# A change to a kernel

A Trainium2 kernel in raw Bass. Each change is traced through the code before it is run; then its result is given, and at the end why.

## The inputs

From the reference program:

~~~python
D_MODEL = 1024
BATCH = 1
SEQ = 1024
DEPTH = 2
GRID_W = 64
CTX_LEN = 256
HEAD_DIM = 64
ROPE_THETA = 10000.0
ROPE_PAIRS_PER_AXIS = HEAD_DIM // 4
QBLOCK = 128
WINDOW = 128
A_HEADS = 8
A_KV_HEADS = 2
B_HEADS = 4
B_V_DIM = 2 * HEAD_DIM
C_HEADS = 8
C_KV_HEADS = 2
N_BRANCHES = 3
A_WIDTH = A_HEADS * HEAD_DIM
B_WIDTH = B_HEADS * B_V_DIM
C_WIDTH = C_HEADS * HEAD_DIM
Q_SIZES = (A_HEADS * HEAD_DIM, B_HEADS * 2 * HEAD_DIM, C_HEADS * HEAD_DIM, N_BRANCHES * D_MODEL)
KV_SIZES = (A_KV_HEADS * HEAD_DIM, A_KV_HEADS * HEAD_DIM, B_HEADS * 2 * HEAD_DIM, B_HEADS * B_V_DIM,
            C_KV_HEADS * HEAD_DIM, C_KV_HEADS * HEAD_DIM)
Q_COLS = sum(Q_SIZES)
IN_COLS = Q_COLS + sum(KV_SIZES)
N_GROUPS = 4
EXPERTS_PER_GROUP = 8
N_EXPERTS = N_GROUPS * EXPERTS_PER_GROUP
TOP_K = 2
EXPERT_HIDDEN = D_MODEL // 2
N_MOD = 6
EPS = 1e-6
NEG_INF = -1e30
kernel_name = "hybrid_diffusion_backbone_ctx_prefix"
~~~

The reference program's inputs, by name, type and shape:

~~~text
x: float32 [1, 1024, 1024]
c: float32 [1, 1024]
ctx: float32 [1, 256, 1024]
c_ctx: float32 [1024]
w_ada: float32 [2, 1024, 6144]
b_ada: float32 [2, 6144]
w_in: float32 [2, 1024, 6144]
a_qnorm: float32 [2, 64]
a_knorm: float32 [2, 64]
b_qnorm: float32 [2, 64]
b_knorm: float32 [2, 64]
c_qnorm: float32 [2, 64]
c_knorm: float32 [2, 64]
lambda_q1: float32 [2, 64]
lambda_k1: float32 [2, 64]
lambda_q2: float32 [2, 64]
lambda_k2: float32 [2, 64]
b_subln: float32 [2, 128]
c_sink: float32 [2, 8]
w_branch_a: float32 [2, 512, 1024]
w_branch_b: float32 [2, 512, 1024]
w_branch_c: float32 [2, 512, 1024]
w_out: float32 [2, 1024, 1024]
w_router_group: float32 [2, 1024, 4]
w_router_expert: float32 [2, 1024, 32]
w_exp_gate: float32 [2, 32, 1024, 512]
w_exp_up: float32 [2, 32, 1024, 512]
w_exp_down: float32 [2, 32, 512, 1024]
~~~

## The kernel

This version passes the check below. Parts that the changes do not touch are left out, as marked.

~~~python
from collections import namedtuple
from contextlib import ExitStack
import math
import numpy as np
import concourse.bass as bass
from concourse import mybir
P = 128
F32 = mybir.dt.float32
F32R = mybir.dt.float32r
BF16 = mybir.dt.bfloat16
I32 = mybir.dt.int32
U32 = mybir.dt.uint32
ALU = mybir.AluOpType
ACT = mybir.ActivationFunctionType
AX = mybir.AxisListType
ds = bass.ds
DEPTH, D, SEQ, CTX = 2, 1024, 1024, 256
T = SEQ + CTX
NT, NL = T // P, SEQ // P
KD = D // P
HD = 64
N_MOD = 6
EPS = 1e-6
NEG = -1e30
GRID_W, THETA = 64, 10000.0
A_Q, B_Q, C_Q, GATES = 0, 512, 1024, 1536
A_K, A_V, B_K, B_V, C_K, C_V = 4608, 4736, 4864, 5376, 5888, 6016
HALF = 256
# ... lines 29 to 31 left out
NG, EG, NE, EH = 4, 8, 32, 512
MAX_JOBS = (2 * T // P + NE) // 2 * 2
Y_COLS = 3 * 512
class Event:
    def __init__(self, sem, slots=0, unit=1):
        self.sem, self.slots, self.unit = sem, slots, unit
    def done(self, g):
        return (g + (1 + self.slots)) * self.unit
    def free(self, g):
        return (g + 1) * self.unit
    def credit(self, eng):
        eng.sem_inc(self.sem, self.slots * self.unit)
def later(g, lag):
    return not isinstance(g, int) or g >= lag
def take_waits(eng, taken):
    eng.sem_inc(taken.sem, 1)
class Stage:
# ... lines 49 to 56 left out
    def ps(self, name, shape, ctx=None):
        return (ctx or self.ctx).enter_context(self.nc.psum_tensor(f"{self.name}_{name}", shape, F32))
# ... lines 59 to 64 left out
    def dma(self, name, slots=0):
        return Event(self.sem(name), slots, 16)
# ... lines 67 to 77 left out
def stage_modulation(nc, io, scr):
    GROUPS, STRIPS, RING = DEPTH * N_MOD * D // 2048, 4, 12
    with Stage(nc, "modulation") as st:
# ... lines 81 to 85 left out
        acc = [st.ps(f"mod_acc{b}", [P, 512]) for b in range(2)]
# ... lines 87 to 91 left out
        add = st.event("mod_bias_added")
# ... lines 93 to 155 left out
def stage_project(nc, io, scr, l, nq):
    with Stage(nc, f"project{l}") as st:
        ident = st.sb("ident", [P, P])
        hT = st.sb("hT", [P, 2, KD, T], F32R)
        with ExitStack() as inner:
            project_heads(nc, io, scr, l, nq, st, inner, ident, hT)
def project_heads(nc, io, scr, l, nq, st, inner, ident, hT):
# ... lines 163 to 165 left out
    w_split = [sb(f"w_split{b}", [P, 2, KD, HALF], F32R) for b in range(2)]
    table = sb("rope_table", [P, 6, NL + 1, 2, HD])
    rope = sb("rope", [P, NL + 1, 2, HD])
    gain = sb("gains", [P, 6, HD])
    square = [sb(f"square{b}", [P, HALF]) for b in range(2)]
# ... lines 171 to 177 left out
    stat = sb("head_stat", [P, 2, 4, 4])
# ... lines 179 to 184 left out
    const_in, rows_in = st.dma("ident_loaded"), st.dma("mod_rows_loaded")
# ... lines 186 to 189 left out
    acc = [st.ps(f"proj_acc{b}", [P, 512], inner) for b in range(4)]
    turn = [st.ps(f"turn_acc{b}", [P, 512], inner) for b in range(2)]
# ... lines 192 to 194 left out
    mm, sq, ss, ms, rt, rs = (st.event("projected"), st.event("head_squares"), st.event("head_sums"),
# ... lines 196 to 199 left out
    tr, ev, v_ev = st.event("head_transposed"), st.event("head_staged"), st.event("values_staged")
# ... lines 201 to 239 left out
    with nc.Block() as block:
# ... lines 241 to 310 left out
        def _(act):
# ... lines 312 to 329 left out
            def norm(t):
                b = t % 2
                act.wait_ge(x_in[t % RING].sem, x_in[t % RING].done(t // RING))
                act.activation(x_square[:, :], xh[t % RING][:, :], ACT.Square,
                               accum_out=n_stat[:, b, 0:1]).then_inc(nsq.sem, 1)
                act.wait_ge(nms.sem, nms.done(t))
                act.activation(n_stat[:, b, 2:3], n_stat[:, b, 1:2], ACT.Sqrt).then_inc(nrt.sem, 1)
# ... lines 337 to 382 left out
        def _(dve):
# ... lines 384 to 394 left out
            def norm(t):
                b, x = t % 2, xh[t % RING]
                if t == 0 or t == NL:
                    dve.wait_ge(rows_in.sem, rows_in.done(2 * (t // NL) + 1))
                    dve.tensor_scalar(rows[:, 1, :], rows[:, 1, :], 1.0, None, ALU.add).then_inc(plus1.sem, 1)
                    dve.wait_ge(plus1.sem, plus1.done(t // NL))
                dve.wait_ge(nsq.sem, nsq.done(t))
                dve.tensor_scalar(n_stat[:, b, 1:2], n_stat[:, b, 0:1], 1.0 / D, EPS, ALU.mult, ALU.add
                                  ).then_inc(nms.sem, 1)
                dve.wait_ge(nrt.sem, nrt.done(t))
                dve.reciprocal(n_stat[:, b, 3:4], n_stat[:, b, 2:3]).then_inc(nrs.sem, 1)
                dve.wait_ge(nrs.sem, nrs.done(t))
                dve.scalar_tensor_tensor(out=x[:, :], in0=x[:, :], scalar=n_stat[:, b, 3:4],
                                         in1=rows[:, 1, :], op0=ALU.mult, op1=ALU.mult).then_inc(nsc.sem, 1)
                dve.wait_ge(nsc.sem, nsc.done(t))
                dve.tensor_tensor(x[:, :], x[:, :], rows[:, 0, :], ALU.add).then_inc(nhd.sem, 1)
            def norm_lo(t):
                dve.wait_ge(nhi.sem, nhi.done(t))
                to = hT[:, :, :, t * P:(t + 1) * P]
# ... lines 414 to 572 left out
def attend_gqa(nc, io, scr, l, nq, st, shared, banded, first=None, before_it=None):
# ... lines 574 to 576 left out
    ident, keys, queries, values, probs, probsT, out, stat, scores, acc = (
# ... lines 578 to 581 left out
    qk, mx, nb, ex, tr, ca, cv, pv, sm, rc, yd = (st.event(f"{tag}_{n}") for n in (
        "scores_done", "row_max", "bias_ready", "exp_done", "probs_transposed", "copied_by_act", "copied_by_dve",
        "values_summed", "denominator", "reciprocal", "out_ready"))
    const_in = shared.const_in
# ... lines 586 to 621 left out
    def loads(sp):
        def load(i, b):
# ... lines 624 to 638 left out
            sp.dma_start(values[b][:, :, :], scr["v"].rearrange("(t p) n -> p t n", p=P)[
                :, :, ds(v_col + (i // 2) * HD, HD)]).then_inc(v_in[b].sem, 16)
        def store(i, b):
            sp.wait_ge(yd.sem, yd.done(i * NS + (b + 1) * nq - 1))
            sp.dma_start(scr["y"][0:nq * P, :].rearrange("(t p) n -> p t n", p=P)[
                :, :, ds(y_col + (i * 2 + b) * HD, HD)], out[b][:, :, :]).then_inc(y_out[b].sem, 16)
        return load, store
    def sync_first(sp):
        load, _ = loads(sp)
        if banded:
            sp.dma_start(band[:, :, :], io["k_band"]).then_inc(band_in.sem, 16)
            sp.dma_start(sink[:, :], io["c_sink"][l].partition_broadcast(P)).then_inc(band_in.sem, 16)
# ... lines 651 to 669 left out
    def tensor(pe):
        def transposes(i, s):
# ... lines 672 to 675 left out
            m.then_inc(tr.sem, 1)
# ... lines 677 to 714 left out
        else:
            pe.wait_ge(const_in.sem, const_in.done(0))
# ... lines 717 to 720 left out
    def scalar(act):
        def copy_out(i, s):
            g, b, n = i * NS + s, s % 2, steps[s].by_act
            act.wait_ge(tr.sem, tr.done(g))
# ... lines 725 to 728 left out
        def body(i):
            for s in range(NS):
# ... lines 731 to 735 left out
                if later(g, 2):
                    act.wait_ge(tr.sem, tr.done(g - 2))
# ... lines 738 to 746 left out
    def vector(dve):
        def copy_out(i, s):
# ... lines 749 to 751 left out
            dve.wait_ge(tr.sem, tr.done(g))
# ... lines 753 to 756 left out
        def finish(i, s):
# ... lines 758 to 764 left out
            dve.reciprocal(stat[:, k, 3:4], stat[:, k, total:total + 1]).then_inc(rc.sem, 1)
# ... lines 766 to 773 left out
        def body(i):
            for s in range(NS):
                g, b, k, sx = i * NS + s, s % 2, s % 4, steps[s]
                dve.wait_ge(qk.sem, qk.done(g))
                dve.tensor_reduce(stat[:, k, 0:1], scores[b][:, sx.cols], AX.X, ALU.max).then_inc(mx.sem, 1)
# ... lines 779 to 792 left out
        if banded:
            dve.wait_ge(band_in.sem, band_in.done(1))
            dve.tensor_copy(ident_r[:, :], ident[:, :]).then_inc(const_split.sem, 1)
            dve.tensor_copy(band_r[:, :, :], band[:, :, :]).then_inc(const_split.sem, 1)
            dve.tensor_scalar(neg_sink[:, :], sink[:, :], -1.0, None, ALU.mult).then_inc(const_split.sem, 1)
# ... lines 798 to 805 left out
def attend_b(nc, io, scr, l, nq, st, shared, before_it):
    NH, VD = 4, 2 * HD
    ident = shared.ident
# ... lines 809 to 813 left out
    p1 = [st.sb(f"p1_{b}", [P, T]) for b in range(2)]
# ... lines 815 to 818 left out
    stat = st.sb("b_stat", [P, 2, 12])
    scores, acc = shared.scores, shared.acc
# ... lines 821 to 827 left out
    lm, cf, df, tr, ca, pv, rc, yd = (
# ... lines 829 to 842 left out
    def loads(sp):
        def load_kv(n, par, prev):
            if prev is not None:
                sp.wait_ge(qk[1].sem, qk[1].done(prev * nq + nq - 1))
            for half in range(2):
                for rep in range(2):
                    for c in range(2):
                        sp.dma_start(keys[rep * HD:(rep + 1) * HD, ds(par, 1), c, half, :].rearrange(
                                         "p o n -> p (o n)").bitcast(F32),
                                     scr["qk"][ds(n * 2 + (SLOT_BK + c), 1), half * HD:(half + 1) * HD, :
                                               ].rearrange("o p n -> (o p) n")).then_inc(k_in.sem, 16)
            if prev is not None:
# ... lines 855 to 858 left out
        def load_q(n, half):
            a, b = (0, nq // 2 * P) if half == 0 else (nq // 2 * P, nq * P)
            if not isinstance(n, int) or n > 0:
# ... lines 862 to 870 left out
    def sync_first(sp):
        load_kv, load_q, _ = loads(sp)
        y_out.credit(sp)
        for j, name in enumerate(("lambda_q1", "lambda_q2", "lambda_k1", "lambda_k2")):
            sp.dma_start(lam_in[:, j, :], io[name][l].partition_broadcast(P)).then_inc(lam_ld.sem, 16)
# ... lines 876 to 892 left out
    def tensor(pe):
        def transposes(n, s):
# ... lines 895 to 897 left out
            if not isinstance(g, int) or g < NH * nq - 1:
# ... lines 899 to 901 left out
            for j in range(sx.n):
                m = pe.transpose(scores[1 - b][:, j * P:(j + 1) * P], p0[b][:, j * P:(j + 1) * P], ident[:, :])
            m.then_inc(tr.sem, 1)
        def sum_values(n, s):
# ... lines 906 to 911 left out
            for j, kt in enumerate(sx.tiles):
                v = values[:, ds(n % 2, 1), kt, :].rearrange("p o n -> p (o n)")
                m = pe.matmul(acc[b][:, 0:VD], probsT[b][:, j, :], v, start=(j == 0), stop=(j == sx.n - 1))
# ... lines 915 to 947 left out
    def scalar(act):
        def copy_out(n, s):
            g, b, w = n * nq + s, s % 2, steps[s].n
            act.wait_ge(tr.sem, tr.done(g))
            if later(g, 2):
                act.wait_ge(pv.sem, pv.done(g - 2))
            act.copy(probsT[b][:, 0:w, :], scores[1 - b][:, 0:w * P].rearrange("p (j n) -> p j n", n=P)
                     ).then_inc(ca.sem, 1)
        def exps(n, s, c, to):
            g, k, sx = n * nq + s, s % 2, steps[s]
            act.wait_ge(nb[c].sem, nb[c].done(g))
            act.activation(to[:, 0:sx.n * P], scores[(s + c) % 2][:, sx.cols], ACT.Exp, scale=SCORE_SCALE,
                           bias=stat[:, k, 2 + c:3 + c], accum_out=stat[:, k, 4 + c:5 + c]
                           ).then_inc(ex[c].sem, 1)
        def body(n):
            for s in range(nq):
                g = n * nq + s
                if later(g, 2):
                    act.wait_ge(tr.sem, tr.done(g - 2))
# ... lines 967 to 970 left out
                exps(n, s, 1, p1[s % 2])
# ... lines 972 to 978 left out
    def vector(dve):
        def row_max(n, s, c):
            g, k, sx = n * nq + s, s % 2, steps[s]
            dve.wait_ge(qk[c].sem, qk[c].done(g))
            dve.tensor_reduce(stat[:, k, c:c + 1], scores[(s + c) % 2][:, sx.cols], AX.X, ALU.max).then_inc(mx[c].sem, 1)
            dve.wait_ge(mx[c].sem, mx[c].done(g))
            dve.tensor_scalar(stat[:, k, 2 + c:3 + c], stat[:, k, c:c + 1], -SCORE_SCALE, None, ALU.mult
                              ).then_inc(nb[c].sem, 1)
        def coefficients(n, s):
# ... lines 988 to 990 left out
            dve.reciprocal(stat[:, k, 6:7], stat[:, k, 5:6]).then_inc(cf.sem, 1)
            if later(g, 2):
                dve.wait_ge(yd.sem, yd.done(g - 2))
            dve.reciprocal(stat[:, k, 8:9], stat[:, k, 4:5]).then_inc(cf.sem, 1)
            dve.wait_ge(cf.sem, cf.done(g * 3))
            dve.tensor_scalar(stat[:, k, 7:8], stat[:, k, 4:5], stat[:, k, 6:7], lam[:, 5:6],
                              ALU.mult, ALU.mult).then_inc(cf.sem, 1)
            w = steps[s].n // 2 * P
            dve.wait_ge(cf.sem, cf.done(g * 3 + 2))
            dve.scalar_tensor_tensor(out=p0[k][:, 0:w], in0=p1[k][:, 0:w], scalar=stat[:, k, 7:8],
                                     in1=p0[k][:, 0:w], op0=ALU.mult, op1=ALU.add).then_inc(dd.sem, 1)
        def finish(n, s):
            g, b = n * nq + s, s % 2
            dve.wait_ge(pv.sem, pv.done(g))
            if s == 0:
                dve.wait_ge(y_out.sem, y_out.free(n))
            dve.tensor_scalar(out[:, ds(n % 2, 1), s, :].rearrange("p o n -> p (o n)"), acc[b][:, 0:VD],
                              stat[:, b, 8:9], None, ALU.mult).then_inc(yd.sem, 1)
# ... lines 1009 to 1019 left out
        dve.tensor_tensor(lam_mul[:, :, :], lam_in[:, 0:2, :], lam_in[:, 2:4, :], ALU.mult).then_inc(lm.sem, 1)
        dve.wait_ge(lm.sem, lm.done(0))
        dve.tensor_reduce(lam[:, 0:2], lam_mul[:, :, :], AX.X, ALU.add).then_inc(lm.sem, 1)
        dve.wait_ge(lm.sem, lm.done(2))
        dve.tensor_tensor(lam[:, 4:5], lam[:, 3:4], lam[:, 2:3], ALU.subtract).then_inc(lm.sem, 1)
        dve.wait_ge(lm.sem, lm.done(3))
        dve.tensor_scalar(lam[:, 5:6], lam[:, 4:5], -lambda_init(l), None, ALU.add).then_inc(lm.sem, 1)
        dve.wait_ge(lm.sem, lm.done(4))
        heads(dve, body)
        coefficients(NH - 1, nq - 1)
        finish(NH - 1, nq - 2)
        finish(NH - 1, nq - 1)
    def gpsimd(pool):
        def body(n):
            for s in range(nq):
# ... lines 1035 to 1041 stand in the diff
                                   ).then_inc(df.sem, 1)
        heads(pool, body)
    return Attention(sync_first, sync, sync_last, tensor, scalar, vector, gpsimd, qk, pv, yd, NH * nq - 1, y_out)
def stage_attend(nc, io, scr, l, nq):
    with Stage(nc, f"attend{l}") as st:
        shared = AttentionBuffers(
            st.dma("constants_loaded"), st.sb("ident", [P, P]), [st.sb(f"keys{b}", [P, 2, T], F32R) for b in range(2)],
            [st.sb(f"queries{b}", [P, T], F32R) for b in range(2)], [st.sb(f"values{b}", [P, NT, HD]) for b in range(2)],
            [st.sb(f"probs{b}", [P, T]) for b in range(2)], [st.sb(f"probsT{b}", [P, NT, P]) for b in range(2)],
            [st.sb(f"out{b}", [P, nq, HD]) for b in range(2)], st.sb("stat", [P, 4, 8]),
            [st.ps(f"scores{b}", [P, 1536]) for b in range(2)], [st.ps(f"out_acc{b}", [P, 512]) for b in range(2)])
        a = attend_gqa(nc, io, scr, l, nq, st, shared, False)
        b = attend_b(nc, io, scr, l, nq, st, shared, a)
        c = attend_gqa(nc, io, scr, l, nq, st, shared, True, first=a, before_it=b)
        with nc.Block() as block:
            @block.sync
            def _(sp):
                sp.dma_start(shared.ident[:, :], io["k_ident"]).then_inc(shared.const_in.sem, 16)
# ... lines 1060 to 1083 left out
def stage_merge(nc, io, scr, l, nq):
    KB = 4
    YK = 3 * KB
    KU = KD + KB
    chunks = [(0, 4), (4, 4)] + ([(8, 2)] if nq > NL else [])
    UC = 3 * KD
    with Stage(nc, f"merge{l}") as st:
        ident = st.sb("ident", [P, P])
        hT = st.sb("hT", [P, 2, KD, 512], F32R)
        yT = st.sb("yT", [P, 2, YK, 512], F32R)
        y = [st.sb(f"y{i}", [P, Y_COLS]) for i in range(4)]
        gain = st.sb("subln_gain", [P, 2 * HD])
        square = st.sb("square", [P, 512])
        stat = st.sb("stat", [P, 4, 4])
        w_raw = [st.sb(f"w_raw{b}", [P, KU, P]) for b in range(3)]
        w_split = [st.sb(f"w_split{b}", [P, 2, KU, P], F32R) for b in range(3)]
        gate = [st.sb(f"gate{b}", [P, 512]) for b in range(3)]
        part = st.sb("part", [P, 512])
# ... lines 1102 to 1108 stand in the diff
            "b_squares", "b_sums", "b_mean_squares", "b_roots", "b_rstd", "b_normed", "b_scaled"))
        g1, tr, yh, yl = (st.event(n) for n in ("gain_scaled", "y_transposed", "yT_hi", "yT_lo"))
        wh, wl, mg, mb, sg, pt, sm, mh, ml = (st.event(n) for n in (
            "w_hi", "w_lo", "gate_products", "branch_products", "gate_ready", "gated_branch", "branch_added",
            "m_hi", "m_lo"))
        i_of, n_tiles = [], 0
# ... lines 1115 to 1120 stand in the diff
                body(c, f)
            body(c, KD - 1)
        def unit(c, f, b):
            return (f + c * KD) * 3 + b
        def ahead(c, f, b, n):
            b += n
            f, b = f + b // 3, b % 3
            if isinstance(f, int) and f >= KD:
                c, f = c + 1, f - KD
            return c, f, b
        with nc.Block() as block:
            @block.sync
            def _(sp):
                def load_w(c, f, b):
                    if c < len(chunks):
                        if later(unit(c, f, b), 3):
                            sp.wait_ge(wl.sem, wl.done(unit(c, f, b) - 3))
# ... lines 1138 to 1168 stand in the diff
            def _(act):
                def split(c, f, b):
                    if c < len(chunks):
                        act.wait_ge(w_in[b].sem, w_in[b].done(f + c * KD))
# ... lines 1173 to 1213 stand in the diff
                def split(c, f, b):
                    if c < len(chunks):
# ... lines 1216 to 1253 stand in the diff
                            if not isinstance(f, int) or f + c * KD > 0:
                                dve.wait_ge(ml.sem, ml.done(f + c * KD - 1))
                            dve.tensor_tensor(m_sum[:, 0:w], gate[b][:, 0:w], acc[:, 3 + b, 0:w], ALU.mult
                                              ).then_inc(pt.sem, 1)
                            continue
                        dve.tensor_tensor(part[:, 0:w], gate[b][:, 0:w], acc[:, 3 + b, 0:w], ALU.mult
                                          ).then_inc(pt.sem, 1)
                        dve.wait_ge(pt.sem, pt.done(u))
                        dve.tensor_tensor(m_sum[:, 0:w], m_sum[:, 0:w], part[:, 0:w], ALU.add).then_inc(sm.sem, 1)
                        dve.wait_ge(sm.sem, sm.done((f + c * KD) * 2 + b - 1))
                    dve.wait_ge(mh.sem, mh.done(f + c * KD))
# ... lines 1265 to 1310 stand in the diff
N_SMALL = C_JOB + MAX_JOBS
def stage_experts(nc, io, scr, l, nq, out):
    with Stage(nc, f"experts{l}") as st:
        logits = st.sb("logits", [P, nq, N_ROUTE])
        row_of = st.sb("row_of", [P, 2, nq], I32)
        weight = st.sb("weight", [P, 2, nq])
        jobs = st.sb("jobs", [1, MAX_JOBS], I32)
        more_pairs = st.sb("more_pairs", [1, 1], I32)
        ident = st.sb("ident", [P, P])
        with ExitStack() as inner:
            output_and_route(nc, io, scr, l, nq, st, inner, ident, logits)
        with ExitStack() as weights:
            raw = [st.sb(f"raw_{n}", [P, 2, 2048], F32, weights) for n in ("gate", "up", "down")]
            raw_in = [[st.dma(f"raw_{n}{half}_loaded") for half in range(2)] for n in ("gate", "up", "down")]
            with ExitStack() as inner:
                deal_rows(nc, io, scr, l, nq, st, inner, logits, row_of, weight, jobs, more_pairs, raw, raw_in)
            with ExitStack() as inner:
                run_experts(nc, io, scr, l, nq, st, inner, ident, jobs, more_pairs, raw, raw_in)
        with ExitStack() as inner:
            combine(nc, io, scr, l, nq, st, inner, row_of, weight, out)
def output_and_route(nc, io, scr, l, nq, st, inner, ident, logits):
# ... lines 1332 to 1342 left out
    hT = [sb(f"hT_tile{b}", [P, KD, P]) for b in range(2)]
    square = sb("square", [P, D])
    stat = sb("norm_stat", [P, 2, 4])
    acc = [st.ps(f"out_acc{b}", [P, D], inner) for b in range(2)]
    acc_t = st.ps("hT_acc", [P, D], inner)
    lg = [st.ps(f"logit_acc{b}", [P, 512], inner) for b in range(2)]
    const_in, rows_in = st.dma("router_loaded"), st.dma("mod_rows_loaded")
    w_in = [st.dma(f"w_loaded{b}") for b in range(RAW)]
    m_in, x_in = ([st.dma(f"{n}{b}") for b in range(2)] for n in ("mT_loaded", "x_loaded"))
    x1_out = [st.dma(f"x1_stored{b}") for b in range(2)]
    h_out = [st.pool_dma(f"h2_stored{b}") for b in range(2)]
    wh, wl, mm, gd, ad = (st.event(n) for n in ("w_hi", "w_lo", "out_products", "out_gated", "x1_ready"))
    sq, ms, rt, rs, plus1, sc, hd, tr, cp, lm, lc = (st.event(n) for n in (
# ... lines 1356 to 1363 left out
    with nc.Block() as block:
        @block.sync
        def _(sp):
# ... lines 1367 to 1379 left out
            for k in range(KD):
                if later(k, RAW):
                    sp.wait_ge(wl.sem, wl.done(k - RAW))
# ... lines 1383 to 1385 left out
            sp.dma_start(ident[:, :], io["k_ident"]).then_inc(const_in.sem, 16)
            sp.dma_start(wr[:, :, :], io["w_router"][l]).then_inc(const_in.sem, 16)
# ... lines 1388 to 1405 left out
        def _(act):
            def copy(t, b):
                act.wait_ge(tr.sem, tr.done(t))
                if later(t, 2):
                    act.wait_ge(lm.sem, lm.done(t - 2))
                act.copy(hT[b][:, :, :], acc_t[:, :].rearrange("p (k n) -> p k n", k=KD)).then_inc(cp.sem, 1)
            def body(p, who):
                for b in range(2):
                    t = p * 2 + b
                    if not isinstance(t, int) or t > 0:
                        copy(t - 1, 1 - b)
                    act.wait_ge(ad.sem, ad.done(t))
                    act.dma_start(scr["x1"][ds(t * P, P), :], o[b][:, :]).then_inc(x1_out[b].sem, 16)
                    act.activation(square[:, :], o[b][:, :], ACT.Square,
                                   accum_out=stat[:, b, 0:1]).then_inc(sq.sem, 1)
                    act.wait_ge(ms.sem, ms.done(t))
                    act.activation(stat[:, b, 2:3], stat[:, b, 1:2], ACT.Sqrt).then_inc(rt.sem, 1)
            for k in range(KD):
                act.wait_ge(w_in[k % RAW].sem, w_in[k % RAW].done(k // RAW))
                act.copy(w[:, 0, k, :], w_raw[k % RAW][:, :]).then_inc(wh.sem, 1)
            pairs(act, body)
            copy(nq - 1, 1)
# ... lines 1428 to 1430 left out
        def _(dve):
# ... lines 1432 to 1435 left out
            def body(p, who):
                for b in range(2):
# ... lines 1438 to 1441 left out
                    dve.tensor_tensor(o[b][:, :], acc[b][:, :], gate[:, who, :], ALU.mult).then_inc(gd.sem, 1)
                    dve.wait_ge(gd.sem, gd.done(t))
                    dve.wait_ge(x_in[b].sem, x_in[b].done(p))
                    dve.tensor_tensor(o[b][:, :], o[b][:, :], x[b][:, :], ALU.add).then_inc(ad.sem, 1)
                    dve.wait_ge(sq.sem, sq.done(t))
                    dve.tensor_scalar(stat[:, b, 1:2], stat[:, b, 0:1], 1.0 / D, EPS, ALU.mult, ALU.add
                                      ).then_inc(ms.sem, 1)
                    dve.wait_ge(rt.sem, rt.done(t))
                    dve.reciprocal(stat[:, b, 3:4], stat[:, b, 2:3]).then_inc(rs.sem, 1)
                    dve.wait_ge(rs.sem, rs.done(t))
                    if later(t, 2):
                        dve.wait_ge(tr.sem, tr.done(t - 2))
                    if later(p, 1):
                        dve.wait_ge(h_out[b].sem, h_out[b].done(p - 1))
                    dve.scalar_tensor_tensor(out=h[b][:, :], in0=o[b][:, :], scalar=stat[:, b, 3:4],
                                             in1=scale[:, who, :], op0=ALU.mult, op1=ALU.mult).then_inc(sc.sem, 1)
                    dve.wait_ge(sc.sem, sc.done(t))
                    dve.tensor_tensor(h[b][:, :], h[b][:, :], shift[:, who, :], ALU.add).then_inc(hd.sem, 1)
                    if later(t, 2):
                        take(t - 2, b)
            for k in range(KD):
                dve.wait_ge(wh.sem, wh.done(k))
                dve.tensor_tensor(w[:, 1, k, :], w_raw[k % RAW][:, :], w[:, 0, k, :].bitcast(F32), ALU.subtract
                                  ).then_inc(wl.sem, 1)
            dve.wait_ge(rows_in.sem, rows_in.done(2))
            dve.tensor_scalar(scale[:, :, :], scale[:, :, :], 1.0, None, ALU.add).then_inc(plus1.sem, 1)
# ... lines 1468 to 1472 left out
        def _(pe):
            PASSES = ((0, 0), (0, 1), (1, 0))
            def first_output():
                pe.wait_ge(m_in[0].sem, m_in[0].done(1))
                for k in range(KD):
                    pe.wait_ge(wl.sem, wl.done(k))
                    for hf in range(D // 512):
                        for i, (a, c) in enumerate(PASSES):
                            m = pe.matmul(acc[0][:, hf * 512:(hf + 1) * 512], mT[0][:, a, k, :],
# ... lines 1482 to 1484 left out
            def output(p, b):
# ... lines 1486 to 1489 left out
                for hf in range(D // 512):
                    for i, (a, c) in enumerate(PASSES):
                        for k in range(KD):
                            m = pe.matmul(acc[b][:, hf * 512:(hf + 1) * 512], mT[b][:, a, k, :],
# ... lines 1494 to 1496 left out
            def transposes(t, b):
# ... lines 1498 to 1502 left out
                m.then_inc(tr.sem, 1)
# ... lines 1504 to 1510 left out
            def body(p, who):
                for b in range(2):
# ... lines 1513 to 1517 left out
                    if isinstance(t, int) and t == 1:
                        pe.wait_ge(const_in.sem, const_in.done(1))
# ... lines 1520 to 1532 left out
def deal_rows(nc, io, scr, l, nq, st, inner, logits, row_of, weight, jobs, more_pairs, raw, raw_in):
# ... lines 1534 to 1554 left out
    acc = st.ps("rank_acc", [P, nq + 1, NE], inner)
# ... lines 1556 to 1678 left out
def run_experts(nc, io, scr, l, nq, st, inner, ident, jobs, more_pairs, raw, raw_in):
    def sb(name, shape, dt=F32):
        return st.sb(name, shape, dt, inner)
    HK = EH // P
    GATE, UP, DOWN = range(3)
    PASSES = ((0, 0), (1, 0), (0, 1))
    lo, hi = NE // 2, MAX_JOBS // 2
# ... lines 1686 to 1691 left out
    hT = sb("hiddenT", [P, 2, HK, P], F32R)
# ... lines 1693 to 1720 left out
    with nc.Block() as block:
# ... lines 1722 to 1740 left out
        def _(pool):
# ... lines 1742 to 1754 left out
            def body(i, last):
                for b in range(2):
# ... lines 1757 to 1761 left out
                    pool.tensor_tensor(w[DOWN][:, 1, 1, :], raw[DOWN][:, 1, :], w[DOWN][:, 0, 1, :].bitcast(F32),
                                       ALU.subtract).then_inc(w_lo_pool.sem, 1)
# ... lines 1764 to 1900 left out
def combine(nc, io, scr, l, nq, st, inner, row_of, weight, out):
    SLOTS = 4
# ... lines 1903 to 1907 left out
    y_in = [[st.pool_dma(f"y{c}_gathered{b}") for b in range(SLOTS)] for c in range(2)]
# ... lines 1909 to 1978 left out
def laid_out(inputs):
    cols = [np.asarray(inputs["c"]).reshape(KD, P).T, np.asarray(inputs["c_ctx"]).reshape(KD, P).T]
    w = np.asarray(inputs["w_in"])
    order = [w[:, :, a:a + n] for a, n in ((A_Q, 512), (B_Q, 512), (C_Q, 512), (B_K, 512), (A_K, P), (C_K, P),
# ... lines 1983 to 1991 left out
def build(nc, io, out, upto=99):
    scr = {n: nc.dram_tensor(n, list(s), dt).ap() for n, s, dt in (
        ("mod", (DEPTH, 2, N_MOD * D), F32),
        ("hT", (2, P, KD, T), F32),
        ("qk", (QK_SLOTS, P, T), F32),
        ("v", (T, V_COLS), F32),
        ("y", (T, Y_COLS), F32),
# ... lines 1999 to 2026 left out
    arrays, io = {}, {}
# ... lines 2028 to 2030 left out
        io[name] = nc.dram_tensor(f"in_{name}_dram", a.shape, mybir.dt.from_np(a.dtype), kind="ExternalInput").ap()
# ... lines 2032 to 2035 left out
~~~

## The check

Each version is built for the chip and then run in the instruction-level simulator with its race detector on. The run must end, and the outputs must be finite and agree with the reference within bounds. A version can fail by a data race, a semaphore race, a deadlock, NaN or inf, wrong values, a read of memory that it has not written, or a refusal by the build. The simulator fills memory that was never written with NaN and refuses most reads of bytes that still belong to an earlier tile.

## Change 1, to the kernel above

~~~diff
--- before.py
+++ after.py
@@ -1035,7 +1035,7 @@
                 g, k, a, w = n * nq + s, s % 2, steps[s].n // 2 * P, steps[s].n * P
                 pool.wait_ge(cf.sem, cf.done(g * 3 + 2))
                 take_waits(pool, taken)
-                pool.tensor_scalar(p1[k][:, a:w], p1[k][:, a:w], stat[:, k, 7:8], None, ALU.mult
+                pool.tensor_tensor(p1[k][:, a:w], p1[k][:, a:w], stat[:, k, 7:8].to_broadcast([P, w - a]), ALU.mult
                                    ).then_inc(p1_scaled.sem, 1)
                 pool.wait_ge(p1_scaled.sem, p1_scaled.done(g))
                 pool.tensor_tensor(p0[k][:, a:w], p0[k][:, a:w], p1[k][:, a:w], ALU.add
@@ -1102,7 +1102,10 @@
         m_sum = st.sb("m_sum", [P, 512])
         m_split = st.sb("m_split", [P, 2, 512], F32R)
         acc = st.ps("acc", [P, 6, 512])
-        const_in, h_in, m_out = st.dma("constants_loaded"), st.dma("hT_loaded"), st.dma("mT_stored")
+        turn = [st.ps(f"turn_acc{b}", [P, 512]) for b in range(2)]
+        const_in, m_out = st.dma("constants_loaded"), st.dma("mT_stored")
+        h_in = [st.dma(f"hT_{n}_loaded") for n in ("hi", "lo")]
+        gain_in = st.dma("gain_loaded")
         y_in = [st.dma(f"y_loaded{i}") for i in range(4)]
         w_in = [st.dma(f"w_loaded{b}") for b in range(3)]
         sq, ss, ms, rt, rs, nr, gn = (st.event(n) for n in (
@@ -1115,6 +1118,10 @@
         for _, n in chunks:
             i_of.append(n_tiles)
             n_tiles += n
+        def pieces(c):
+            n = chunks[c][1]
+            order = [(i, j) for i in range(n) for j in (0, 2)] + [(i, 1) for i in range(n)]
+            return [(i_of[c] * 3 + q, i, j) for q, (i, j) in enumerate(order)]
         def units(eng, c, body):
             body(c, 0)
             with eng.Fori(1, KD - 1) as f:
@@ -1138,31 +1145,41 @@
                         sp.dma_start(w_raw[b][:, :, :].rearrange("p k n -> p (k n)"),
                                      io["w_merge"][l][ds(f, 1), b, :, :, :].rearrange("o p k n -> p (o k n)")
                                      ).then_inc(w_in[b].sem, 16)
-                def load_tokens(c):
+                def load_y(c, i):
+                    t = chunks[c][0] + i
+                    sp.dma_start(y[i][:, :], scr["y"][t * P:(t + 1) * P, :]).then_inc(y_in[i].sem, 16)
+                def load_hT(c, half):
                     t0, n = chunks[c]
-                    for i in range(n):
-                        if c > 0:
-                            sp.wait_ge(tr.sem, tr.done(i_of[c - 1] + i))
-                        sp.dma_start(y[i][:, :], scr["y"][(t0 + i) * P:(t0 + i + 1) * P, :]).then_inc(y_in[i].sem, 16)
-                    if c > 0:
-                        sp.wait_ge(mg.sem, mg.done(unit(c, 0, 0) - 1))
-                    for half in range(2):
-                        sp.dma_start(hT[:, half, :, 0:n * P].bitcast(F32),
-                                     scr["hT"][half, :, :, t0 * P:(t0 + n) * P]).then_inc(h_in.sem, 16)
+                    sp.dma_start(hT[:, half, :, 0:n * P].bitcast(F32), scr["hT"][half, :, :, t0 * P:(t0 + n) * P]
+                                 ).then_inc(h_in[half].sem, 16)
                 def body(c, f):
                     t0, n = chunks[c]
                     for b in range(3):
                         load_w(*ahead(c, f, b, 3))
+                    if isinstance(f, int) and f == KD - 1 and c + 1 < len(chunks):
+                        sp.wait_ge(mg.sem, mg.done(unit(c, f, 2)))
+                        for half in range(2):
+                            load_hT(c + 1, half)
                     sp.wait_ge(ml.sem, ml.done(f + c * KD))
                     sp.dma_start(scr["mT"].rearrange("c p k n -> p c k n")[:, :, ds(f, 1), t0 * P:(t0 + n) * P
                                                                               ].rearrange("p c o n -> p c (o n)"),
                                  m_split[:, :, 0:n * P].bitcast(F32)).then_inc(m_out.sem, 16)
+                    if isinstance(f, int) and f == 0 and c + 1 < len(chunks):
+                        sp.wait_ge(tr.sem, tr.done(pieces(c)[-1][0]))
+                        for i in range(chunks[c + 1][1]):
+                            load_y(c + 1, i)
                 sp.dma_start(ident[:, :], io["k_ident"]).then_inc(const_in.sem, 16)
-                sp.dma_start(gain[:, :], io["b_subln"][l].partition_broadcast(P)).then_inc(const_in.sem, 16)
-                for b in range(3):
-                    load_w(0, 0, b)
+                load_y(0, 0)
+                load_w(0, 0, 0)
+                load_hT(0, 0)
+                load_y(0, 1)
+                load_w(0, 0, 1)
+                sp.dma_start(gain[:, :], io["b_subln"][l].partition_broadcast(P)).then_inc(gain_in.sem, 16)
+                load_y(0, 2)
+                load_hT(0, 1)
+                load_y(0, 3)
+                load_w(0, 0, 2)
                 for c in range(len(chunks)):
-                    load_tokens(c)
                     units(sp, c, body)
                 sp.wait_ge(m_out.sem, m_out.done(len(chunks) * KD - 1))
             @block.scalar
@@ -1173,41 +1190,46 @@
                         if later(unit(c, f, b), 3):
                             act.wait_ge(mb.sem, mb.done(unit(c, f, b) - 3))
                         act.copy(w_split[b][:, 0, :, :], w_raw[b][:, :, :]).then_inc(wh.sem, 1)
-                def prepare(c):
-                    for i in range(chunks[c][1]):
-                        n = i_of[c] + i
-                        act.wait_ge(y_in[i].sem, y_in[i].done(c))
-                        if later(n, 1):
-                            act.wait_ge(ss.sem, ss.done(n - 1))
-                        act.activation(square[:, :], y[i][:, 512:1024], ACT.Square).then_inc(sq.sem, 1)
-                        act.wait_ge(ms.sem, ms.done(n))
-                        act.activation(stat[:, 2, :], stat[:, 1, :], ACT.Sqrt).then_inc(rt.sem, 1)
-                        if i:
-                            copy_hi(c, i - 1)
-                    copy_hi(c, chunks[c][1] - 1)
-                def copy_hi(c, i):
+                def norm(c, i):
                     n = i_of[c] + i
-                    act.wait_ge(tr.sem, tr.done(n))
-                    act.copy(yT[:, 0, :, i * P:(i + 1) * P],
-                             acc[:, (n % 2) * 3:(n % 2) * 3 + 3, :].rearrange("p b (j n) -> p (b j) n", n=P)
-                             ).then_inc(yh.sem, 1)
+                    act.wait_ge(y_in[i].sem, y_in[i].done(c))
+                    if later(n, 1):
+                        act.wait_ge(ss.sem, ss.done(n - 1))
+                    act.activation(square[:, :], y[i][:, 512:1024], ACT.Square).then_inc(sq.sem, 1)
+                    act.wait_ge(ms.sem, ms.done(n))
+                    act.activation(stat[:, 2, :], stat[:, 1, :], ACT.Sqrt).then_inc(rt.sem, 1)
+                def round_y(c, number, i, j):
+                    act.wait_ge(tr.sem, tr.done(number))
+                    if c:
+                        act.wait_ge(mb.sem, mb.done(unit(c, 0, 0) - 1))
+                    act.copy(yT[:, 0, j * KB:(j + 1) * KB, i * P:(i + 1) * P],
+                             turn[number % 2][:, :].rearrange("p (j n) -> p j n", n=P)).then_inc(yh.sem, 1)
                 def body(c, f):
                     w = chunks[c][1] * P
                     for b in range(3):
                         u = unit(c, f, b)
+                        if isinstance(f, int) and f == 0 and b < 2:
+                            for piece in pieces(c)[4 * (c == 0) if b == 0 else 6:6 if b == 0 else None]:
+                                round_y(c, *piece)
                         split(*ahead(c, f, b, 2))
                         act.wait_ge(mg.sem, mg.done(u))
                         if later(u, 3):
                             act.wait_ge(pt.sem, pt.done(u - 3))
                         act.activation(gate[b][:, 0:w], acc[:, b, 0:w], ACT.Sigmoid).then_inc(sg.sem, 1)
+                        if isinstance(f, int) and f == KD - 1 and b < 2 and c + 1 < len(chunks):
+                            for i in range(chunks[c + 1][1] // 2):
+                                norm(c + 1, b * (chunks[c + 1][1] // 2) + i)
                     act.wait_ge(sm.sem, sm.done((f + c * KD) * 2 + 1))
                     if not isinstance(f, int) or f + c * KD > 0:
                         act.wait_ge(m_out.sem, m_out.done(f + c * KD - 1))
                     act.copy(m_split[:, 0, 0:w], m_sum[:, 0:w]).then_inc(mh.sem, 1)
                 split(0, 0, 0)
+                for piece in pieces(0)[0:4]:
+                    round_y(0, *piece)
                 split(0, 0, 1)
+                for i in range(chunks[0][1]):
+                    norm(0, i)
                 for c in range(len(chunks)):
-                    prepare(c)
                     units(act, c, body)
             @block.vector
             def _(dve):
@@ -1216,38 +1238,42 @@
                         dve.wait_ge(wh.sem, wh.done(unit(c, f, b)))
                         dve.tensor_tensor(w_split[b][:, 1, :, :], w_raw[b][:, :, :],
                                           w_split[b][:, 0, :, :].bitcast(F32), ALU.subtract).then_inc(wl.sem, 1)
-                def prepare(c):
-                    for i in range(chunks[c][1]):
-                        n = i_of[c] + i
-                        dve.wait_ge(sq.sem, sq.done(n))
-                        dve.tensor_reduce(stat[:, 0, :], square[:, :].rearrange("p (h d) -> p h d", h=4), AX.X,
-                                          ALU.add).then_inc(ss.sem, 1)
-                        dve.wait_ge(ss.sem, ss.done(n))
-                        dve.tensor_scalar(stat[:, 1, :], stat[:, 0, :], 1.0 / (2 * HD), EPS, ALU.mult, ALU.add
-                                          ).then_inc(ms.sem, 1)
-                        dve.wait_ge(rt.sem, rt.done(n))
-                        dve.reciprocal(stat[:, 3, :], stat[:, 2, :]).then_inc(rs.sem, 1)
-                        dve.wait_ge(rs.sem, rs.done(n))
-                        yb = y[i][:, 512:1024].rearrange("p (h d) -> p h d", h=4)
-                        dve.tensor_tensor(yb, yb, stat[:, 3, :].unsqueeze(2).to_broadcast([P, 4, 2 * HD]), ALU.mult
-                                          ).then_inc(nr.sem, 1)
-                        dve.wait_ge(nr.sem, nr.done(n))
-                        dve.tensor_tensor(yb, yb, gain[:, :].unsqueeze(1).to_broadcast([P, 4, 2 * HD]), ALU.mult
-                                          ).then_inc(gn.sem, 1)
-                        if i:
-                            copy_lo(c, i - 1)
-                    copy_lo(c, chunks[c][1] - 1)
-                def copy_lo(c, i):
+                def norm(c, i):
                     n = i_of[c] + i
-                    dve.wait_ge(yh.sem, yh.done(n))
-                    dve.tensor_tensor(yT[:, 1, :, i * P:(i + 1) * P],
-                                      acc[:, (n % 2) * 3:(n % 2) * 3 + 3, :].rearrange("p b (j n) -> p (b j) n", n=P),
-                                      yT[:, 0, :, i * P:(i + 1) * P].bitcast(F32), ALU.subtract).then_inc(yl.sem, 1)
+                    dve.wait_ge(sq.sem, sq.done(n))
+                    dve.tensor_reduce(stat[:, 0, :], square[:, :].rearrange("p (h d) -> p h d", h=4), AX.X,
+                                      ALU.add).then_inc(ss.sem, 1)
+                    dve.wait_ge(ss.sem, ss.done(n))
+                    dve.tensor_scalar(stat[:, 1, :], stat[:, 0, :], 1.0 / (2 * HD), EPS, ALU.mult, ALU.add
+                                      ).then_inc(ms.sem, 1)
+                    dve.wait_ge(rt.sem, rt.done(n))
+                    dve.reciprocal(stat[:, 3, :], stat[:, 2, :]).then_inc(rs.sem, 1)
+                    dve.wait_ge(rs.sem, rs.done(n))
+                    yb = y[i][:, 512:1024].rearrange("p (h d) -> p h d", h=4)
+                    dve.tensor_tensor(yb, yb, stat[:, 3, :].unsqueeze(2).to_broadcast([P, 4, 2 * HD]), ALU.mult
+                                      ).then_inc(nr.sem, 1)
+                    dve.wait_ge(nr.sem, nr.done(n))
+                    dve.tensor_tensor(yb, yb, gain[:, :].unsqueeze(1).to_broadcast([P, 4, 2 * HD]), ALU.mult
+                                      ).then_inc(gn.sem, 1)
+                def rest_of_y(c, number, i, j):
+                    dve.wait_ge(yh.sem, yh.done(number))
+                    to = yT[:, :, j * KB:(j + 1) * KB, i * P:(i + 1) * P]
+                    dve.tensor_tensor(to[:, 1], turn[number % 2][:, :].rearrange("p (j n) -> p j n", n=P),
+                                      to[:, 0].bitcast(F32), ALU.subtract).then_inc(yl.sem, 1)
                 def body(c, f):
                     w = chunks[c][1] * P
                     for b in range(3):
                         u = unit(c, f, b)
+                        if isinstance(f, int) and f == KD - 1 and 0 < b and c + 1 < len(chunks):
+                            for i in range(chunks[c + 1][1] // 2):
+                                norm(c + 1, (b - 1) * (chunks[c + 1][1] // 2) + i)
+                        if isinstance(f, int) and f == 0 and b == 0:
+                            for piece in pieces(c)[4 * (c == 0):6]:
+                                rest_of_y(c, *piece)
                         split(*ahead(c, f, b, 2))
+                        if isinstance(f, int) and f == 0 and b == 0:
+                            for piece in pieces(c)[6:]:
+                                rest_of_y(c, *piece)
                         dve.wait_ge(sg.sem, sg.done(u))
                         dve.wait_ge(mb.sem, mb.done(u))
                         if b == 0:
@@ -1265,46 +1291,75 @@
                     dve.tensor_tensor(m_split[:, 1, 0:w], m_sum[:, 0:w], m_split[:, 0, 0:w].bitcast(F32),
                                       ALU.subtract).then_inc(ml.sem, 1)
                 split(0, 0, 0)
+                for piece in pieces(0)[0:4]:
+                    rest_of_y(0, *piece)
                 split(0, 0, 1)
-                dve.wait_ge(const_in.sem, const_in.done(1))
+                dve.wait_ge(gain_in.sem, gain_in.done(0))
                 dve.tensor_scalar(gain[:, :], gain[:, :], 1.0 - lambda_init(l), None, ALU.mult).then_inc(g1.sem, 1)
                 dve.wait_ge(g1.sem, g1.done(0))
+                for i in range(chunks[0][1]):
+                    norm(0, i)
                 for c in range(len(chunks)):
-                    prepare(c)
                     units(dve, c, body)
             @block.tensor
             def _(pe):
+                PASSES = ((0, 0), (1, 0), (0, 1))
+                def gate_pass(c, f, b, i):
+                    w, (a, x) = chunks[c][1] * P, PASSES[i]
+                    for k in range(KD):
+                        m = pe.matmul(acc[:, b, 0:w], w_split[b][:, a, k, :], hT[:, x, k, 0:w],
+                                      start=(i == 0 and k == 0), stop=(i == 2 and k == KD - 1))
+                    if i == 2:
+                        m.then_inc(mg.sem, 1)
+                def branch(c, f, b):
+                    w = chunks[c][1] * P
+                    for i, (a, x) in enumerate(PASSES):
+                        for k in range(KB):
+                            m = pe.matmul(acc[:, 3 + b, 0:w], w_split[b][:, a, KD + k, :], yT[:, x, b * KB + k, 0:w],
+                                          start=(i == 0 and k == 0), stop=(i == 2 and k == KB - 1))
+                    m.then_inc(mb.sem, 1)
+                def turn_y(c, number, i, j):
+                    if j == 1:
+                        pe.wait_ge(gn.sem, gn.done(i_of[c] + i))
+                    else:
+                        pe.wait_ge(y_in[i].sem, y_in[i].done(c))
+                    if number >= 2:
+                        pe.wait_ge(yl.sem, yl.done(number - 2))
+                    for k in range(KB):
+                        m = pe.transpose(turn[number % 2][:, k * P:(k + 1) * P],
+                                         y[i][:, (j * KB + k) * P:(j * KB + k + 1) * P], ident[:, :])
+                    m.then_inc(tr.sem, 1)
+                def free(c, f, b):
+                    u = unit(c, f, b)
+                    pe.wait_ge(wl.sem, wl.done(u))
+                    if later(u, 3):
+                        pe.wait_ge(pt.sem, pt.done(u - 3))
+                def first_body(c):
+                    todo = pieces(c)
+                    for b in range(3):
+                        for i in range(3):
+                            for piece in todo[:2]:
+                                turn_y(c, *piece)
+                            todo = todo[2:]
+                            if i == 0:
+                                free(c, 0, b)
+                            if b == 0 and i in (0, 2):
+                                pe.wait_ge(h_in[i // 2].sem, h_in[i // 2].done(c))
+                            gate_pass(c, 0, b, i)
+                    pe.wait_ge(yl.sem, yl.done(pieces(c)[-1][0]))
+                    for b in range(3):
+                        branch(c, 0, b)
                 def body(c, f):
-                    w = chunks[c][1] * P
+                    if isinstance(f, int) and f == 0:
+                        first_body(c)
+                        return
                     for b in range(3):
-                        u = unit(c, f, b)
-                        pe.wait_ge(wl.sem, wl.done(u))
-                        if later(u, 3):
-                            pe.wait_ge(pt.sem, pt.done(u - 3))
-                        for bank, act_T, k0, n in ((b, hT, 0, KD), (3 + b, yT, KD, KB)):
-                            for i, (a, x) in enumerate(((0, 0), (0, 1), (1, 0))):
-                                for k in range(n):
-                                    kk = k if act_T is hT else b * KB + k
-                                    m = pe.matmul(acc[:, bank, 0:w], w_split[b][:, a, k0 + k, :],
-                                                  act_T[:, x, kk, 0:w], start=(i == 0 and k == 0),
-                                                  stop=(i == 2 and k == n - 1))
-                            m.then_inc(mg.sem if act_T is hT else mb.sem, 1)
-                pe.wait_ge(const_in.sem, const_in.done(1))
+                        free(c, f, b)
+                        for i in range(3):
+                            gate_pass(c, f, b, i)
+                        branch(c, f, b)
+                pe.wait_ge(const_in.sem, const_in.done(0))
                 for c in range(len(chunks)):
-                    for i in range(chunks[c][1]):
-                        n = i_of[c] + i
-                        pe.wait_ge(gn.sem, gn.done(n))
-                        if c and i < 2:
-                            pe.wait_ge(pt.sem, pt.done(unit(c, 0, 0) - 1))
-                        if i >= 2:
-                            pe.wait_ge(yl.sem, yl.done(n - 2))
-                        for j in range(YK):
-                            bank = (n % 2) * 3 + j // 4
-                            m = pe.transpose(acc[:, bank, (j % 4) * P:(j % 4 + 1) * P], y[i][:, j * P:(j + 1) * P],
-                                             ident[:, :])
-                        m.then_inc(tr.sem, 1)
-                    pe.wait_ge(h_in.sem, h_in.done(c * 2 + 1))
-                    pe.wait_ge(yl.sem, yl.done(i_of[c] + chunks[c][1] - 1))
                     units(pe, c, body)
 N_ROUTE = NG + NE
 C_PICK4, C_PICK32, C_TILE, C_JOB = 0, 4, 36, 46
~~~

### Trace

1. The diff in order.
   - `attend_b.gpsimd`: `tensor_scalar` becomes `tensor_tensor` with `stat[:, k, 7:8]` broadcast.
   - Merge allocation: `turn`, two PSUM tensors of [P, 512]. `h_in` is split in two, and `gain_in` is new.
   - `pieces(c)`: a new numbering for `tr`, `yh` and `yl`.
   - SP: loads of `y` and `hT` move into bodies 0 and KD-1.
   - ACT: `prepare` becomes `norm` and `round_y`, spread over bodies.
   - DVE: the same split, `norm` and `rest_of_y`.
   - PE: `first_body` interleaves transposes with gate passes, and branches come after all gates.

2. Pool operand. The output and `in0` are `p1[k][:, a:w]`, and the broadcast has w - a columns, so the shapes agree. All operands are SBUF fp32. The Trainium skill's GPSIMD page lists `TENSOR_TENSOR` among what this engine runs and bars it from PSUM. `pool.wait_ge(cf.sem, cf.done(g * 3 + 2))` still precedes the read of column 7. Each partition is handled alone, so no core reads another core's rows. Closed.

3. PSUM space. `acc` takes 6 × 2 KiB and `turn` takes 2 × 2 KiB: 16 KiB, exactly eight banks. No other PSUM tensor is printed for this stage. Each `turn` tensor fills its own bank.

4. Piece numbers. For n=4 the order is (0,0),(0,2),(1,0),(1,2),(2,0),(2,2),(3,0),(3,2),(0,1),(1,1),(2,1),(3,1). Chunk 0 is 0..11, chunk 1 (`i_of` 4) is 12..23, and chunk 2 (n=2, `i_of` 8) is 24..29. Does each engine increment in that order? PE takes pairs. ACT for c=0 takes [0:4] ahead of the bodies, [4:6] at b=0 and [6:] at b=1; for c≥1 it takes [0:6] and [6:]. DVE matches. For chunk 2, [6:] is empty and [0:6] is everything. So `done(number)` is right on all three.

5. Start, PE against ACT and DVE. PE does pieces 0,1, `free(0,0,0)` (wl 0), `h_in[0]`, pass 0, pieces 2,3 (yl 0,1), pass 1, pieces 4,5 (yl 2,3), `h_in[1]`, pass 2. ACT does split 0, rounds 0..3, split 1, norms 0..3, rounds 4,5, split 2, then `mg.done(0)`. DVE does split 0, rests 0..3, split 1, gain, norms, rests 4,5, split 2, rests 6..11. SP issues every first load without a wait, since units 0..2 fail `later(u, 3)`. Nothing here waits on a later item.

6. Does body(0,0) stick at the delayed branches? ACT at b=1 rounds 6..11, then `split(0,1,0)` waits `mb.done(0)`. PE reaches branch 0 only after the gates of b=2, which need wl 2 and yl 11. Split 2 ran on ACT at b=0 and on DVE before rests 6..11. PE's pieces 8..11 need gn 0..3, finished by norms placed earlier. PE waits for no sigmoid in this trip. So mb 0 arrives and ACT goes on to `mg.done(1)`. DVE stands at sg 0 (issued before round 6) and mb 0, and both come. No cycle.

7. Middle trip, f=3, c=0. The symbolic `f` turns off the `isinstance(f, int) and ...` branches, so each unit is `free`, three passes, branch. `free` for u=9 waits wl 9 and pt 6. `w_split[0]` is rewritten by ACT only after `mb.done(u - 3)`. Branch follows gate on PE, whose page states that matmuls start and complete in program order, so mb also covers the gate reads, including in `first_body`.

8. Last trip, body(0,7). ACT: split unit 23, mg 21, sigmoid, then norms 4,5 waiting on ms. DVE at b=0 does split 23, sg 21, mb 21 and pt; at b=1 it starts with norms 4,5. ACT issued `sq` for norm 4 after the b=0 sigmoid, so ms returns. ACT then does split 24 (mb 21), mg 22 and norms 6,7; DVE does split 24, sg 22, mb 22, then norms 6,7 at b=2. The two orders agree. Into chunk 2, n//2 is 1, so norms 8 and 9 cover both tiles.

9. Chunk 1 start. PE pieces 12,13 need `y_in[0].done(1)` and yl 10,11. Gate b=0 needs wl 24 and pt 21, both produced in body(0,7). Pieces 14..17 need yl 12..15, which ACT and DVE supply in their [0:6] loops. Neither loop needs a later gate. Piece 18 needs yl 16. Parity continues, because 12 and 24 are even.

10. Overwrites of `y`. `load_y(1, i)` follows `tr.done(11)`. Is ACT's square or DVE's gain write of `y[i]` still open? Piece (i,1) waits `gn.done(i)`, which follows sq, nr and gn, so tr 11 carries both. While PE reads columns 0:512 and 1024:1536, norm writes 512:1024: disjoint bytes. Each `y_in[i]` has one load outstanding, and its waiters precede tr.

11. Overwrites of `hT`. SP waits `mg.done(unit(c, f, 2))` at f=7, unit 23 for c=0, the final gate. PE completes in order, so all reads of chunk 0 have ended. Pass 1 is `(1, 0)`, using only the hi half; pass 2 is `(0, 1)`, after `h_in[1]`. Separate semaphores keep the halves' counts from mixing; the DMA page warns against sharing one between flights. Does the SP wait stall its loads? The three `load_w` calls precede it, and gate 23 needs split 23, which needs nothing still to come from SP.

12. Overwrites of `yT`. For c>0 `round_y` waits `mb.done(unit(c, 0, 0) - 1)`, the last branch of the previous chunk; DVE's lo half follows `yh`. PE waits for yl of the final piece before the first branch.

13. PSUM neighbours. PE rewrites `turn[number % 2]` after `yl.done(number - 2)`; ACT's read precedes DVE's by `yh`. ACT on one turn bank beside DVE or PE on the other is a different bank. Do transposes between gate passes clear the gate's written bits? The Trainium skill's PSUM page confines the clearing to the bank written, and `turn` lies outside `acc`. Gate bank b keeps one `start`, at i=0 and k=0.

14. Norm scratch. `square` is rewritten after `ss.done(n - 1)`. `stat` column 1 is rewritten after rt, and column 2 by ACT after the next ms, which DVE issues past its wait on rs. Column 3 follows the wait on nr. The moved calls keep these lines.

15. Initial constants. DVE waits `gain_in.done(0)` before scaling and then g1. PE waits `const_in.done(0)` for `ident`, and one DMA now feeds that semaphore.

16. Stores. ACT overwrites `m_split` after `m_out.done(f + c * KD - 1)`; DVE's half follows mh. The final SP wait is kept.

17. Weighing. No place leads to a failure. The riskiest new access is the early `load_hT(c + 1, half)` under chunk c's last unit, closed by `sp.wait_ge(mg.sem, mg.done(unit(c, f, 2)))`. The risk of a cycle in `first_body` is closed by the matching slices on ACT and DVE. The forecast is a pass.

Verdict before the run: it passes the check (chance of passing: 90 in 100).

### Result

The version passed the check. It also gave the right result on a Trainium2 chip.

## Why change 1 passed

A near version deadlocked:

~~~text
DeadlockException: Deadlock detected!
simulate(): machine quiescent with 17 timeline(s) still parked — deadlock:
  core 0 I-13502: parked on SemWait { wait: SyncWait { sync_type: semaphore, id: 112, ant_name: Some("merge0_m_lo"), wait_mode: sem_ge_imm, wait_value: Some(8), wait_reg: None }, receive_overhead_ns: 0 }
  core 0 I-13757: parked on SemWait { wait: SyncWait { sync_type: semaphore, id: 245, ant_name: Some("merge0_b_mean_squares"), wait_mode: sem_ge_imm, wait_value: Some(5), wait_reg: None }, receive_overhead_ns: 8 }
[cut]
~~~

From that version to this one:

~~~diff
--- before.py
+++ after.py
@@ -1265,4 +1265,7 @@
                     for b in range(3):
                         u = unit(c, f, b)
+                        if isinstance(f, int) and f == KD - 1 and 0 < b and c + 1 < len(chunks):
+                            for i in range(chunks[c + 1][1] // 2):
+                                norm(c + 1, (b - 1) * (chunks[c + 1][1] // 2) + i)
                         if isinstance(f, int) and f == 0 and b == 0:
                             for piece in pieces(c)[4 * (c == 0):6]:
@@ -1272,7 +1275,4 @@
                             for piece in pieces(c)[6:]:
                                 rest_of_y(c, *piece)
-                        if isinstance(f, int) and f == KD - 1 and 0 < b and c + 1 < len(chunks):
-                            for i in range(chunks[c + 1][1] // 2):
-                                norm(c + 1, (b - 1) * (chunks[c + 1][1] // 2) + i)
                         dve.wait_ge(sg.sem, sg.done(u))
                         dve.wait_ge(mb.sem, mb.done(u))
~~~

The change could most easily have broken where ACT and DVE weave the next chunk's norms into unit bodies, at `f == KD - 1`. ACT runs `norm(c + 1, ...)` at the end of trips b=0 and b=1, before the next trip's `split`. DVE must therefore take the same norms before its own split of that next trip: the condition `f == KD - 1 and 0 < b` stands above `split(*ahead(c, f, b, 2))`.

In the near version those DVE lines stood below the split. At c=0, f=7, b=1, `ahead(0, 7, 1, 2)` is unit 24, so DVE waits `wh.done(24)`. ACT copies unit 24 only at its own b=1, after norms 4 and 5. Norm 4 on ACT waits `ms.done(4)`, value 5, and DVE issues that increment only after its split.

The message shows this wait: `merge0_b_mean_squares`, `Some(5)`. The other printed wait, `merge0_m_lo` at 8, is `ml.done(7)`, SP's store wait in the last body. The DVE entry lies in the cut part, so its wait on `wh` is likely rather than shown. The rule comes from the code and the message: where ACT's norm waits on DVE and DVE's split waits on ACT, and ACT places the norm before the split, DVE's in-order stream must place the norm before the split too.

The trace in hindsight. The forecast was right. Step 8 decided it: it ran body(0,7) on both engines and found that DVE "at b=1 it starts with norms 4,5" while ACT issues `sq` for norm 4 after the b=0 sigmoid. That is the order the near version lacked.

Step 6 is false in "the gates of b=2, which need wl 2 and yl 11". The pieces woven between gates end with piece 11, which waits `yl.done(9)`; `yl.done(11)` is waited after all gates, before branch 0. Its conclusion stands.

Step 17 named the `load_hT` overwrite as riskiest; the near version points to the norm placement. The result settles the cycle doubts in steps 5, 6, 8 and 9 for the simulator, and the chip gave the right result too.

To carry over. When work for the next chunk is woven into another loop's trips on two engines that wait on each other, list each engine's order at the last trip and check that the work falls on the same side of every other mutual wait, here the `wh` split.
